# A change to a kernel

A Trainium2 kernel in Tile for eight cores. Each change is traced through the code before it is run; then its result is given, and at the end why.

## The inputs

From the reference program:

~~~python
D_MODEL = 1024
BATCH = 1
SEQ = 1024
DEPTH = 2
GRID_W = 64
CTX_LEN = 256
MLA_HEADS = 8
MLA_NOPE_DIM = 64
MLA_ROPE_DIM = 32
MLA_V_DIM = 64
MLA_Q_RANK = 256
MLA_KV_RANK = 128
MLA_QK_DIM = MLA_NOPE_DIM + MLA_ROPE_DIM
GDN_HEADS = 4
GDN_HEAD_DIM = 128
GDN_WIDTH = GDN_HEADS * GDN_HEAD_DIM
GDN_CONV = 5
GDN_CHUNK = 64
N_DIR = 2
D_MIX = MLA_HEADS * MLA_V_DIM + GDN_WIDTH
D_FF = 4 * D_MODEL
ROPE_THETA = 10000.0
NORM_EPS = 1e-6
Q_BLOCK = 128
IN_SIZES = (MLA_Q_RANK, MLA_KV_RANK, MLA_ROPE_DIM, 3 * GDN_WIDTH, GDN_WIDTH, N_DIR * GDN_HEADS, N_DIR * GDN_HEADS)
D_IN = MLA_Q_RANK + MLA_KV_RANK + MLA_ROPE_DIM + 4 * GDN_WIDTH + 2 * N_DIR * GDN_HEADS
kernel_name = "hybrid_mla_gdn_prefix_dit"
_drawn_inputs = setup_float32
def setup_float32(seed: int = 0) -> dict:
    key = jax.random.key(0)
    ks = jax.random.split(key, 24)
    f32 = jnp.float32
    L = DEPTH
    def nrm(k, shape, scale):
        return jax.random.normal(k, shape, f32) * scale
    def gain(k, shape):
        return 1.0 + 0.02 * jax.random.normal(k, shape, f32)
    dt = jnp.exp(jax.random.uniform(ks[14], (L, N_DIR, GDN_HEADS), f32, math.log(1e-3), math.log(1e-1)))
    return {
        "x": nrm(ks[0], (BATCH, SEQ, D_MODEL), 1.0),
        "c": nrm(ks[1], (BATCH, D_MODEL), 1.0),
        "ctx": nrm(ks[2], (BATCH, CTX_LEN, D_MODEL), 1.0),
        "c_ctx": nrm(ks[3], (D_MODEL,), 1.0),
        "w_ada": nrm(ks[4], (L, D_MODEL, 6 * D_MODEL), 0.5 * D_MODEL ** -0.5),
        "b_ada": nrm(ks[5], (L, 6 * D_MODEL), 0.01),
        "norm1_g": gain(ks[6], (L, D_MODEL)),
        "w_in": nrm(ks[7], (L, D_MODEL, D_IN), D_MODEL ** -0.5),
        "q_a_g": gain(ks[8], (L, MLA_Q_RANK)),
        "w_q_b": nrm(ks[9], (L, MLA_Q_RANK, MLA_HEADS * MLA_QK_DIM), MLA_Q_RANK ** -0.5),
        "kv_a_g": gain(ks[10], (L, MLA_KV_RANK)),
        "w_kv_b": nrm(ks[11], (L, MLA_KV_RANK, MLA_HEADS * (MLA_NOPE_DIM + MLA_V_DIM)), MLA_KV_RANK ** -0.5),
        "conv_w": nrm(ks[12], (L, GDN_CONV, 3 * GDN_WIDTH), GDN_CONV ** -0.5),
        "a_log": jnp.log(jax.random.uniform(ks[13], (L, N_DIR, GDN_HEADS), f32, 1.0, 16.0)),
        "dt_bias": dt + jnp.log(-jnp.expm1(-dt)),
        "gdn_norm_g": gain(ks[15], (L, GDN_HEAD_DIM)),
        "w_out": nrm(ks[16], (L, D_MIX, D_MODEL), D_MIX ** -0.5),
        "norm2_g": gain(ks[17], (L, D_MODEL)),
        "w_ff1": nrm(ks[18], (L, D_MODEL, D_FF), D_MODEL ** -0.5),
        "w_ff2": nrm(ks[19], (L, D_FF, D_MODEL), D_FF ** -0.5),
        "final_norm_g": gain(ks[20], (D_MODEL,)),
    }
def setup_float32(seed=0):
    import zlib
    import numpy as np
    out = dict(_drawn_inputs(seed))
    spreads = {}
    factors = {'ctx': 3.812,
     'c_ctx': 2.847,
     'norm1_g': 8.0,
     'q_a_g': 8.0,
     'kv_a_g': 8.0,
     'gdn_norm_g': 8.0,
     'norm2_g': 4.438,
     'final_norm_g': 2.942}
    for name, (base, spread) in spreads.items():
        noise = np.random.default_rng([zlib.crc32(name.encode()), seed]).standard_normal(out[name].shape)
        drawn = base * np.exp(spread * noise) if base else spread * noise
        out[name] = __import__('jax').numpy.asarray(drawn.astype(out[name].dtype))
    for name, factor in factors.items():
        out[name] = (out[name] * factor).astype(out[name].dtype)
    return out
def setup_inputs():
    return {k: jnp.asarray(v).astype(jnp.bfloat16) for k, v in setup_float32(0).items()}
~~~

## The kernel

This version passes the check below. Parts that the changes do not touch are left out, as marked.

~~~python
from concourse import mybir
import concourse.bass as bass
import numpy as np
from concourse.kernels.custom_comms.mesh import tile_mesh_allgather_device, tile_mesh_alltoall_device
BF = mybir.dt.bfloat16
F32 = mybir.dt.float32
F16 = mybir.dt.float16
AF = mybir.ActivationFunctionType
ALU = mybir.AluOpType
AX = mybir.AxisListType
G = [list(range(8))]
C8 = ("core_a", "core_b", "hbm")
EPS = 1e-6
NW = 9
SETLN = "natural_log_exp_and_others"
SETSI = "silu_and_others"
def input_shard_spec():
    return {
        "x": (None, C8, None),
        "ctx": (None, C8, None),
        "w_ada": (None, None, C8),
        "b_ada": (None, C8),
        "w_q_b": (None, None, C8),
        "w_kv_b": (None, None, C8),
    }
def _consts():
    i = np.arange(128)
    P, Q = i[:, None], i[None, :]
    f16 = [np.eye(128), 60000.0 * np.eye(128), -60000.0 * (P > Q)]
    for bs in (1, 2, 4, 8, 16, 32, 64):
        same = (P // (2 * bs)) == (Q // (2 * bs))
        f16.append(-1.0 * (same & ((P // bs) % 2 == 0) & ((Q // bs) % 2 == 1)))
    f16.append(-1.0 * (((P // 2) == (Q // 2)) & (P % 2 == 1) & (Q % 2 == 0)))
    c16 = np.concatenate([np.asarray(a, np.float16) for a in f16], axis=1)
    c32 = np.concatenate([(P <= Q).astype(np.float32), (P < 4).astype(np.float32), (P >= 4).astype(np.float32)], axis=1)
    dirs = np.tile(np.array([[1.0, 0.0]] * 4 + [[0.0, 1.0]] * 4, np.float32).reshape(1, 16), (128, 1))
    n = np.arange(1024)
    inv = (10000.0 ** (-np.arange(8, dtype=np.float32) / 8)).astype(np.float32)
    ang = np.concatenate([(n // 64)[:, None] * inv, (n % 64)[:, None] * inv], axis=1)
    cs, sn = np.cos(ang).T, np.sin(ang).T
    tab = np.concatenate([cs, cs, sn, sn], axis=0).astype(np.float32)
    return c16, c32, tab, dirs
def kernel(tc, ins, outs):
    nc = tc.nc
    V, A, T, GP, SY = nc.vector, nc.scalar, nc.tensor, nc.gpsimd, nc.sync
    c16_np, c32_np, tab_np, dir_np = _consts()
    c16_d = nc.inline_tensor(c16_np, name="cst16")
    c32_d = nc.inline_tensor(c32_np, name="cst32")
    tab_d = nc.inline_tensor(tab_np, name="ropetab")
    dir_d = nc.inline_tensor(dir_np, name="dirsel")
    tabq_d = nc.inline_tensor((tab_np * np.float32(96.0 ** -0.5)).astype(np.float16), name="ropetabq")
    fence = [None]
    NS = mybir.DependencyInfo(mybir.DependencyClass.NoSync, mybir.DependencyReason.DATA)
    tabops = []
    def to_table(name):
        f = A.preload_act_table_set(name)
        for o in tabops:
            tc.add_manual_dep(f.ins, o.ins.name, NS, reason="table order")
        tabops.clear()
        return f
    def act(out, in_, func, **kw):
        r = A.activation(out, in_, func, **kw)
        if func in (AF.Exp, AF.Ln) and fence[0] is not None:
            tc.add_manual_dep(r.ins, fence[0].ins.name, NS, reason="table order")
            tabops.append(r)
        return r
    with tc.sbuf_pool(name="sb", bufs=1) as P, tc.sbuf_pool(name="wp", bufs=NW) as WP, \
            tc.psum_pool(name="psA", bufs=4) as PA, tc.psum_pool(name="psB", bufs=4) as PB:
        def sb(shape, dt, name, tag=None):
            return P.tile(shape, dt, name=name, tag=tag or name)
        def psa(p, n, dt=F32):
            t = PA.tile([128, 512 if dt == F32 else 1024], dt, name="psa", tag="psa")
            return t[0:p, 0:n]
        def psb(p, n, dt=F32):
            t = PB.tile([128, 512 if dt == F32 else 1024], dt, name="psb", tag="psb")
            return t[0:p, 0:n]
        rowc = sb([28, 128], BF, "rowc")
        A.dma_start(out=rowc[0:8, :], in_=ins["c"][0].rearrange("(k p) -> k p", p=128))
        A.dma_start(out=rowc[8:16, :], in_=ins["c_ctx"][:].rearrange("(k p) -> k p", p=128))
        c16 = sb([128, 11 * 128], F16, "c16")
        A.dma_start(out=c16[:, 0:128], in_=c16_d[:, 0:128])
        A.dma_start(out=rowc[16:28, :], in_=ins["b_ada"][:, :].rearrange("l (k p) -> (l k) p", p=128))
        xl = sb([128, 1024], BF, "xl", "t_snd")
        SY.dma_start(out=xl[:], in_=ins["x"][0])
        xcx = sb([32, 1024], BF, "xcx", "t_osnd")
        SY.dma_start(out=xcx[:], in_=ins["ctx"][0])
        rows = sb([48, 128], BF, "rows")
        cvr = sb([120, 128], BF, "cvr")
        ald = sb([8, 2, 2], BF, "ald")
        c32 = sb([128, 130], F32, "c32")
        tabk = sb([64, 128], F32, "tabk")
        dirt = sb([128, 2], F32, "dirt")
        tabq = sb([64, 1024], F16, "tabq")
        wqs = sb([128, 2, 2, 128], BF, "wqs")
        wkvs = sb([128, 2, 128], BF, "wkvs")
        def wslot():
            return WP.tile([128, 4096], BF, name="w", tag="w")
        stream, gate = [], [None]
        SYNC = mybir.DependencyInfo(mybir.DependencyClass.Sync, mybir.DependencyReason.DATA)
        def wdma(out, in_):
            d = SY.dma_start(out=out, in_=in_)
            if len(stream) >= 3:
                tc.add_manual_dep(d.ins, stream[-3].ins.name, SYNC, reason="bounded prefetch")
            if gate[0] is not None:
                tc.add_manual_dep(d.ins, gate[0][0].ins.name, SYNC, reason="prefetch window")
                gate[0] = (gate[0][0], gate[0][1] - 1) if gate[0][1] > 1 else None
            stream.append(d)
        def load_cols(src, c0, n, extra=None, nsplit=2):
            w = wslot()
            v = w[:].rearrange("p (k c) -> p k c", k=8)
            kk = 8 // nsplit
            for q in range(nsplit):
                wdma(out=v[:, q * kk:(q + 1) * kk, 0:n],
                             in_=src[q * kk * 128:(q + 1) * kk * 128, c0:c0 + n].rearrange("(k p) c -> p k c", p=128))
            if extra is not None:
                e0, en = extra
                wdma(out=v[:, :, n:n + en], in_=src[:, e0:e0 + en].rearrange("(k p) c -> p k c", p=128))
            return v
        def load_ada(l):
            return [load_cols(ins["w_ada"][l], 0, 512), load_cols(ins["w_ada"][l], 512, 256)]
        def load_win(l, then=None):
            s = ins["w_in"][l]
            m = load_cols(s, 0, 416, extra=(2464, 16))
            if then is not None:
                then()
            r = [load_cols(s, 416 + 512 * i, 512) for i in range(3)]
            return r + [m, load_cols(s, 1952, 512)]
        def load_wout(l):
            return [load_cols(ins["w_out"][l], 512 * i, 512) for i in range(2)]
        def load_w1(l):
            return [load_cols(ins["w_ff1"][l], 512 * i, 512) for i in range(8)]
        def load_w2(l):
            r = []
            for i in range(8):
                w = wslot()
                v = w[:].rearrange("p (k c) -> p k c", k=4)
                for q in range(2):
                    wdma(out=v[:, 2 * q:2 * q + 2, :],
                                 in_=ins["w_ff2"][l][i * 512 + q * 256:i * 512 + (q + 1) * 256, :].rearrange("(k p) c -> p k c", p=128))
                r.append(v)
            return r
        wada = load_ada(0)
        GP.dma_start(out=rows[0:16, :], in_=ins["norm1_g"][:, :].rearrange("l (k p) -> (l k) p", p=128))
        GP.dma_start(out=rows[16:32, :], in_=ins["norm2_g"][:, :].rearrange("l (k p) -> (l k) p", p=128))
        GP.dma_start(out=rows[32:40, :], in_=ins["final_norm_g"][:].rearrange("(k p) -> k p", p=128))
        GP.dma_start(out=rows[40:44, :], in_=ins["q_a_g"][:, :].rearrange("l (k p) -> (l k) p", p=128))
        GP.dma_start(out=rows[44:46, :], in_=ins["kv_a_g"][:, :])
        GP.dma_start(out=rows[46:48, :], in_=ins["gdn_norm_g"][:, :])
        pidA = SY.partition_id()
        def small_loads():
            SY.dma_start(out=tabk[:], in_=tab_d[:, bass.ds(pidA * 128, 128)])
            SY.dma_start(out=dirt[:], in_=dir_d[:, bass.ds(pidA * 2, 2)])
            for l in range(2):
                qsrc = ins["w_q_b"][l].rearrange("(k p) c -> p k c", p=128)
                SY.dma_start(out=wqs[:, l, :, 0:32], in_=qsrc[:, :, 64:96])
                SY.dma_start(out=wqs[:, l, :, 32:48], in_=qsrc[:, :, 80:96])
                SY.dma_start(out=wqs[:, l, :, 48:64], in_=qsrc[:, :, 64:80])
                SY.dma_start(out=wqs[:, l, :, 64:128], in_=qsrc[:, :, 0:64])
                SY.dma_start(out=wkvs[:, l, 0:64], in_=ins["w_kv_b"][l][:, 64:128])
                SY.dma_start(out=wkvs[:, l, 64:128], in_=ins["w_kv_b"][l][:, 0:64])
            SY.dma_start(out=c32[:], in_=c32_d[:, :])
        win = load_win(0, small_loads)
        SY.dma_start(out=c16[:, 128:1408], in_=c16_d[:, 128:1408])
        SY.dma_start(out=tabq[:], in_=tabq_d[:, :])
        ident = c16[:, 0:128]
        bigI = c16[:, 128:256]
        negU = c16[:, 256:384]
        def negm(i):
            return c16[:, (3 + i) * 128:(4 + i) * 128]
        negL1 = c16[:, 10 * 128:11 * 128]
        Uf = c32[:, 0:128]
        dsel = c32[0:8, 128:130]
        idb = sb([128, 128], BF, "idb")
        V.tensor_copy(idb[:], ident)
        ones_b = sb([128, 128], BF, "ones_b")
        V.memset(ones_b[:], 1.0)
        ones1024 = sb([128, 128], BF, "ones1024")
        V.memset(ones1024[:], 1.0 / 1024)
        ones256 = sb([128, 128], BF, "ones256")
        V.memset(ones256[:], 1.0 / 256)
        ones128 = sb([128, 128], BF, "ones128")
        V.memset(ones128[:], 1.0 / 128)
        onesf = sb([128, 128], F32, "onesf")
        V.memset(onesf[:], 1.0)
        epst = sb([128, 1], F32, "epst")
        V.memset(epst[:], EPS)
# ... lines 187 to 194 left out
        A.dma_start(out=ald[:, :, 0], in_=ins["a_log"].rearrange("l d h -> (d h) l"))
        A.dma_start(out=ald[:, :, 1], in_=ins["dt_bias"].rearrange("l d h -> (d h) l"))
        A.dma_start(out=cvr[:], in_=ins["conv_w"][:, :, :].rearrange("l t (b p) -> (l t b) p", p=128))
# ... lines 198 to 200 left out
        def ada(l, w):
            ps = psa(128, 12).rearrange("p (m v) -> p m v", v=2)
            for m in range(6):
                wv = w[m // 4]
                mm = m % 4
                for k in range(8):
                    T.matmul(ps[:, m, :], lhsT=wv[:, k, mm * 128:(mm + 1) * 128], rhs=scT[:, :, k],
                             start=(k == 0), stop=(k == 7))
            my = sb([128, 6, 2], F32, "mymod%d" % l)
            V.tensor_tensor(my[:], ps, colc[:, 16 + 6 * l:22 + 6 * l].unsqueeze(2).to_broadcast([128, 6, 2]), ALU.add)
            tile_mesh_allgather_device(tc, mods[l][:].rearrange("p r m v -> p r (m v)"),
                                       my[:].rearrange("p m v -> p (m v)"), "R p f -> S p R f", replica_groups=G, stream="m")
# ... lines 213 to 231 left out
        Vt = sb([128, 10, 65], F16, "Vt")
        GP.memset(Vt[:, :, 64:65], 1.0)
        ebuf = sb([128, 10, 12, 8], F16, "ebuf")
        GP.memset(ebuf[:, 0, :, :], 0.0)
        GP.memset(ebuf[:, 9, :, :], 0.0)
        cvw = sb([128, 120], F32, "cvw")
        nexpa = sb([8, 2], F32, "nexpa")
        dtb = sb([8, 2], F32, "dtb")
        def late_consts():
            cv_ps = psa(128, 120, BF)
            T.transpose(cv_ps, cvr[:, :], idb[0:120, 0:120])
            V.tensor_copy(cvw[:], cv_ps)
            act(nexpa[:], ald[:, :, 0], AF.Exp)
            V.tensor_scalar(nexpa[:], nexpa[:], -1.0, None, ALU.mult)
            V.tensor_copy(dtb[:], ald[:, :, 1])
        def make_diag(l):
            diag = sb([128, 12, 5, 128], BF, "diag", "t_diag")
            for b in range(12):
                for t in range(5):
                    V.tensor_scalar(diag[:, b, t, :], ident, cvw[:, 60 * l + 12 * t + b:60 * l + 12 * t + b + 1], None, ALU.mult)
            return diag
        pidV = V.partition_id()
        pidP = GP.partition_id()
        pidS = A.partition_id()
        def rev(pid, i):
            return i + (pid // 4) * (7 - 2 * i)
        def modv(l, i, v):
            return mods[l][:].rearrange("p r m v -> p (r m) v")[:, 8 * i:8 * i + 8, v]
        def rstd_from(ps_ap, out):
            n = ps_ap.shape
            act(ps_ap, ps_ap, AF.Ln, bias=epst[:, 0:1])
            act(out, ps_ap, AF.Exp, scale=-0.5)
        def norm_mod(l, gcol, ish, isc, N, name):
            sq = sb([128, 8, 160], BF, "sq", "t_sq")
            ss = psa(128, N)
            for hlf in range(2):
                act(sq[:, 4 * hlf:4 * hlf + 4, 0:N], xT[:, 4 * hlf:4 * hlf + 4, 0:N], AF.Square)
                for k in range(4 * hlf, 4 * hlf + 4):
                    T.matmul(ss, lhsT=ones1024[:], rhs=sq[:, k, 0:N], start=(k == 0), stop=(k == 7))
            rstd_from(ss, ss)
            nv = 2 if N == 160 else 1
            am = sb([128, 2, 8], F32, "am")
            for v in range(nv):
                V.scalar_tensor_tensor(am[:, v, :], modv(l, isc, v), 1.0, gcol, ALU.add, ALU.mult)
            xr = sb([128, 8, 160], F32, "xr", "t_xr")
            h = sb([128, 8, 160], F16, "h", "t_h")
            for hlf in range(2):
                V.tensor_tensor(xr[:, 4 * hlf:4 * hlf + 4, 0:N], xT[:, 4 * hlf:4 * hlf + 4, 0:N],
                                ss.unsqueeze(1).to_broadcast([128, 4, N]), ALU.mult)
                for k in range(4 * hlf, 4 * hlf + 4):
                    if k % 2 == 0:
                        V.tensor_scalar(h[:, k, 0:128], xr[:, k, 0:128], am[:, 0, k:k + 1], modv(l, ish, 0)[:, k:k + 1], ALU.mult, ALU.add)
                    else:
                        A.activation(h[:, k, 0:128], xr[:, k, 0:128], AF.Identity, scale=am[:, 0, k:k + 1], bias=modv(l, ish, 0)[:, k:k + 1])
                    if nv == 2:
                        (GP if k % 2 == 0 else V).tensor_scalar(h[:, k, 128:160], xr[:, k, 128:160], am[:, 1, k:k + 1],
                                                                modv(l, ish, 1)[:, k:k + 1], ALU.mult, ALU.add)
            return h
        def mm8(out, wv, c0, n, h, N=160):
            for k in range(8):
                T.matmul(out, lhsT=wv[:, k, c0:c0 + n], rhs=h[:, k, 0:N], start=(k == 0), stop=(k == 7))
        def layer(l, win, diag):
# ... lines 294 to 296 left out
            if l == 1:
                GP.memset(qT[32:34, :], 0.0)
            h = norm_mod(l, cols[:, 8 * l:8 * l + 8], 0, 1, 160, "n1")
            V.tensor_scalar(wm[:, :, 432:448], wm[:, :, 400:416], -1.0, None, ALU.mult)
            V.tensor_copy(wm[:, :, 448:464], wm[:, :, 384:400])
            if l == 0:
                late_consts()
            lat = psb(128, 480).rearrange("p (b t) -> p b t", b=3)
            for b in range(3):
                mm8(lat[:, b, :], wm, b * 128, 128, h)
            lsq = sb([128, 3, 160], BF, "lsq")
            act(lsq[:], lat, AF.Square)
            abp = psb(8, 320).rearrange("p (b t) -> p b t", b=2)
            mm8(abp[:, 0, :], wm, 416, 8, h)
            mm8(abp[:, 1, :], wm, 424, 8, h)
            krp = psb(128, 320).rearrange("p (b t) -> p b t", b=2)
            mm8(krp[0:32, 0, :], wm, 384, 32, h)
            mm8(krp[32:64, 0, :], wm, 432, 32, h)
            lss = psb(128, 320).rearrange("p (b t) -> p b t", b=2)
            T.matmul(lss[:, 0, :], lhsT=ones256[:], rhs=lsq[:, 0, :], start=True, stop=False)
            T.matmul(lss[:, 0, :], lhsT=ones256[:], rhs=lsq[:, 1, :], start=False, stop=True)
            T.matmul(lss[:, 1, :], lhsT=ones128[:], rhs=lsq[:, 2, :], start=True, stop=True)
            gt = sb([8, 2, 160], F32, "gt")
# ... lines 320 to 336 left out
            kpr = sb([32, 8, 160], F16, "kpr")
            tile_mesh_allgather_device(tc, kpr[:], kps[:], "R p f -> S p R f", replica_groups=G, stream="m")
            ge = sb([8, 2, 160], F32, "ge")
            act(ge[:], gt[:], AF.Abs)
            act(ge[:], ge[:], AF.Exp, scale=-1.0)
            act(ge[:], ge[:], AF.Ln, bias=1.0)
            V.scalar_tensor_tensor(gt[:], gt[:], 0.0, ge[:], ALU.max, ALU.add)
            gbs = sb([8, 2, 2, 160], F32, "gbs", "t_cq")
            V.tensor_scalar(gbs[:, 0, 0, :], gt[:, 0, :], nexpa[:, l:l + 1], None, ALU.mult)
            act(gbs[:, 0, 1, :], gt[:, 1, :], AF.Exp, scale=-1.0)
            sfence = to_table(SETSI)
            V.tensor_copy(gbs[:, 1, :, 0:128], gbs[:, 0, :, 0:128][:, :, ::-1])
            V.tensor_copy(gbs[:, 1, :, 128:160], gbs[:, 0, :, 128:160][:, :, ::-1])
            gsel = sb([8, 2, 160], F32, "gsel")
            V.tensor_scalar(gsel[:], gbs[:, 0], dsel[:, 0:1], None, ALU.mult)
            V.scalar_tensor_tensor(gsel[:], gbs[:, 1], dsel[:, 1:2], gsel[:], ALU.mult, ALU.add)
            grc = sb([1, 8, 320], F32, "grc", "t_gbo")
            tile_mesh_alltoall_device(tc, grc[:], gsel[:].rearrange("p b t -> p (b t)"), "R (S a) f -> S a R f", replica_groups=G, stream="g")
            pb = sb([128, 12, 2, 132], F16, "pb", "t_pb")
            for q in range(4):
                ps = psa(128, 480).rearrange("p (b t) -> p b t", b=3)
                for bb in range(3):
                    b = 3 * q + bb
                    mm8(ps[:, bb, :], win[b // 4], (b % 4) * 128, 128, h)
                (V.tensor_copy if q % 2 == 0 else A.copy)(pb[:, 3 * q:3 * q + 3, 0, 2:130], ps[:, :, 0:128])
                (V.tensor_copy if q % 2 == 1 else A.copy)(pb[:, 3 * q:3 * q + 3, 1, 2:34], ps[:, :, 128:160])
            edg = sb([128, 12, 8], F16, "edg")
            GP.tensor_copy(edg[:, :, 0:4].rearrange("p b (r t) -> p b r t", r=2), pb[:, :, :, 2:4])
            GP.tensor_copy(edg[:, :, 4:6], pb[:, :, 0, 128:130])
            GP.tensor_copy(edg[:, :, 6:8], pb[:, :, 1, 32:34])
            tile_mesh_allgather_device(tc, ebuf[:, 1:9].rearrange("p r b e -> p r (b e)"),
                                       edg[:].rearrange("p b e -> p (b e)"), "R p f -> S p R f", replica_groups=G, stream="e")
            sz = sb([128, 4, 160], F16, "sz")
            def silu(out, in_):
                s = A.activation(out, in_, AF.Silu)
                tc.add_manual_dep(s.ins, sfence.ins.name, NS, reason="table order")
                tabops.append(s)
            for q in range(2):
                zp = psa(128, 320).rearrange("p (b t) -> p b t", b=2)
                for bb in range(2):
                    mm8(zp[:, bb, :], win[4], (2 * q + bb) * 128, 128, h)
                silu(sz[:, 2 * q:2 * q + 2, :], zp)
            if l == 0:
                diag = make_diag(0)
            cn = sb([1, 2, 8, 32], F32, "cn", "t_osnd")
            gv = grc[:].rearrange("o r (b t) -> o b r t", b=2)
            V.tensor_scalar(cn[:], gv[:, :, :, 128:160], dirt[0:1, 0:1], None, ALU.mult)
            for j in range(2):
                V.scalar_tensor_tensor(cn[:, j], gv[:, j, ::-1, 128:160], dirt[0:1, 1:2], cn[:, j], ALU.mult, ALU.add)
            gcp = psa(128, 20)
            for j in range(2):
                for s in range(8):
                    T.matmul(gcp[:, 8 * j + s:8 * j + s + 1], lhsT=grc[0:1, s, 160 * j:160 * j + 128], rhs=onesf[0:1, 0:1],
                             start=True, stop=True)
                for c in range(2):
                    T.matmul(gcp[:, 16 + 2 * j + c:17 + 2 * j + c], lhsT=cn[0:1, j, 4 * c:4 * c + 4, :].rearrange("o r t -> o (r t)"),
                             rhs=onesf[0:1, 0:1], start=True, stop=True)
            gcol = sb([128, 2, 10], F32, "gcol")
            gl8 = gcp[:, 0:16].rearrange("p (j s) -> p j s", j=2)
            V.tensor_scalar(gcol[:, :, 2:10], gl8, dirt[:, 0:1], None, ALU.mult)
            V.scalar_tensor_tensor(gcol[:, :, 2:10], gl8[:, :, ::-1], dirt[:, 1:2], gcol[:, :, 2:10], ALU.mult, ALU.add)
            V.tensor_copy(gcol[:, :, 0:2], gcp[:, 16:20].rearrange("p (j c) -> p j c", j=2))
            V.tensor_copy(pb[:, :, :, 0:2],
                          ebuf[:, bass.ds(pidV, 1), :, 4:8].rearrange("p a b (r t) -> p (a b) r t", r=2))
            V.tensor_copy(pb[:, :, 0, 130:132], ebuf[:, bass.ds(pidV + 2, 1), :, 0:2].rearrange("p a b t -> p (a b) t"))
            V.tensor_copy(pb[:, :, 1, 34:36], ebuf[:, bass.ds(pidV + 2, 1), :, 2:4].rearrange("p a b t -> p (a b) t"))
            cq = sb([128, 12, 164], F16, "cq", "t_cq")
            for q in range(4):
                ps = psa(128, 492).rearrange("p (b t) -> p b t", b=3)
                for bb in range(3):
                    b = 3 * q + bb
                    src = pb[:, b].rearrange("p r t -> p (r t)")
                    for t in range(5):
                        T.matmul(ps[:, bb, :], lhsT=diag[:, b, t, :], rhs=src[:, t:t + 164], start=(t == 0), stop=(t == 4))
                silu(cq[:, 3 * q:3 * q + 3, :], ps)
            fence[0] = to_table(SETLN)
# ... lines 413 to 432 left out
            def attention():
# ... lines 434 to 437 left out
                def tokview(b, piece):
                    if piece == 0:
                        return ag4[:, :, b, 128:160]
                    return ag4[:, 4 * (piece - 1):4 * piece, b, 0:128]
                PIECES = ((1, 256, 512), (2, 768, 512), (0, 0, 256))
# ... lines 443 to 531 left out
            steps = attention()
            def pump(n=1):
                for _ in range(n):
                    next(steps, None)
            def c3(ap):
                return ap.rearrange("p (c t) -> p c t", t=128)
            GRP = ((0, 4), (4, 4), (8, 2))
# ... lines 539 to 570 left out
            L = sb([128, 10, 128], F16, "L", "t_h")
            for (c0, n) in GRP:
                et = psa(128, n * 128, F16)
                for c in range(n):
                    T.transpose(c3(et)[:, c, :], E[:, c0 + c, :], ident)
                A.copy(L[:, c0:c0 + n], c3(et))
            pump(6)
            o3 = sb([128, 3, 1280], F16, "o3", "t_pb")
            for i in range(8):
                sP = rcv[:, bass.ds(rev(pidP, i), 1), :].rearrange("p a (j t) -> p (a j) t", j=3)
                GP.tensor_copy(o3[:, :, 32 * i:32 * i + 32], sP[:, :, 128:160])
                s = rcv[:, bass.ds(rev(pidV, i), 1), :].rearrange("p a (j t) -> p (a j) t", j=3)
                arrived = V.tensor_copy(o3[:, :, 256 + 128 * i:384 + 128 * i], s[:, :, 0:128])
            Xt = sb([128, 10, 128], F16, "Xt", "t_cq")
            k3t = sb([128, 3, 10, 128], F16, "k3t", "t_snd")
            kbg, ktl, vbt = k3t[:, 0], k3t[:, 1], k3t[:, 2]
            qd = sb([128, 10, 128], F16, "qd", "t_csq")
            for (c0, n) in ((2, 4), (6, 4), (0, 2)):
                for d0 in range(c0, c0 + n, 2):
                    kq = psa(128, 512).rearrange("p (c j t) -> p c j t", c=2, j=2)
                    for c in range(2):
                        cs = slice((d0 + c) * 128, (d0 + c + 1) * 128)
                        T.matmul(kq[:, c, :, :], lhsT=o3[:, 1, cs], rhs=o3[:, 0:2, cs], start=True, stop=True)
                    for c in range(2):
                        V.scalar_tensor_tensor(L[:, d0 + c], kq[:, c, 1, :], gcol[:, 1, d0 + c:d0 + c + 1],
                                               L[:, d0 + c], ALU.mult, ALU.mult)
                    V.tensor_tensor(dqk[:, d0:d0 + 2], kq[:, :, 0, :], E[:, d0:d0 + 2], ALU.mult)
                idn = ident.unsqueeze(1).to_broadcast([128, n, 128])
                V.tensor_tensor(Lm[:, c0:c0 + n], L[:, c0:c0 + n], negL1.unsqueeze(1).to_broadcast([128, n, 128]), ALU.mult)
                V.tensor_tensor(Xt[:, c0:c0 + n], Lm[:, c0:c0 + n], idn, ALU.add)
                xp_ = psa(128, n * 128)
                for c in range(n):
# ... lines 603 to 611 left out
            def tok_major(c0, n):
                kp = psa(128, n * 128, F16)
                vp = psa(128, n * 128, F16)
                for c in range(n):
                    cs = slice((c0 + c) * 128, (c0 + c + 1) * 128)
                    T.transpose(c3(kp)[:, c, :], o3[:, 1, cs], ident)
                    T.transpose(c3(vp)[:, c, :], o3[:, 2, cs], ident)
                for c in range(n):
                    A.activation(kbg[:, c0 + c], c3(kp)[:, c, :], AF.Identity, scale=bg[:, c0 + c:c0 + c + 1])
                    A.activation(ktl[:, c0 + c], c3(kp)[:, c, :], AF.Identity, scale=etl[:, c0 + c:c0 + c + 1])
                V.tensor_tensor(vbt[:, c0:c0 + n], c3(vp), gcol[:, 1, c0:c0 + n].unsqueeze(2).to_broadcast([128, n, 128]), ALU.mult)
            IGRP = ((2, 4), (6, 4), (0, 2))
            for li in range(1, 7):
                bs = 1 << li
                nb = 128 // (2 * bs)
                Y = Ys[li % 2]
                def half(t, c, s):
                    return t[:, c, :].rearrange("p (n s b) -> p n s b", s=2, b=bs)[:, :, s, :]
                def halves(t, c0, n, s):
                    return t[:, c0:c0 + n, :].rearrange("p c (n s b) -> p (c n) s b", s=2, b=bs)[:, :, s, :]
                mk = negm(li).rearrange("p (n s b) -> p n s b", s=2, b=bs)[:, :, 1, :]
                for (c0, n) in IGRP:
# ... lines 634 to 645 left out
                    if li < 6:
                        zt = psa(128, n * 64)
                        zt3 = zt.rearrange("p (c n b) -> p c n b", n=nb, b=bs)
                        for c in range(n):
                            T.matmul(zt3[:, c], lhsT=Y[:, c0 + c, :], rhs=half(Xt, c0 + c, 0), start=True, stop=False)
                            T.matmul(zt3[:, c], lhsT=ident, rhs=half(Xt, c0 + c, 0), start=False, stop=True)
                        A.copy(halves(Xt, c0, n, 0), zt.rearrange("p (c b) -> p c b", b=bs))
                        if li < 5:
                            GP.memset(halves(Y, c0, n, 1), 0.0)
                    pump(1)
                if li == 2:
                    tok_major(0, 2)
                elif li == 3:
                    tok_major(2, 4)
                elif li == 4:
                    tok_major(6, 4)
                elif li == 5 and l == 0:
                    ada(1, wada1)
            nwT = sb([128, 10, 128], F16, "nwT", "t_rn")
            for (c0, n) in GRP:
                wp_ = psa(128, n * 128)
                for c in range(n):
                    T.matmul(c3(wp_)[:, c, :], lhsT=kbg[:, c0 + c, :], rhs=X[:, c0 + c, :], start=True, stop=True)
                A.mul(nwT[:, c0:c0 + n], c3(wp_), -1.0)
            osnd = sb([128, 8, 160], F16, "osnd", "t_osnd")
            S16 = None
            for c in range(10):
                vp = psa(128, 128)
                T.matmul(vp, lhsT=X[:, c, :], rhs=vbt[:, c, :], start=True, stop=(c == 0))
                if c > 0:
                    T.matmul(vp, lhsT=nwT[:, c, :], rhs=S16[:], start=False, stop=True)
                vn = P.tile([128, 128], F16, name="vn", tag="vn", bufs=2)
                V.tensor_copy(vn[:], vp)
                need_o = c >= 2 or not last
                Sn = P.tile([128, 128], F16, name="S16", tag="S16", bufs=2)
                if c < 9:
                    sp = psa(128, 128)
                    T.matmul(sp, lhsT=ktl[:, c, :], rhs=vn[:], start=True, stop=True)
                    if c == 0:
                        V.tensor_copy(Sn[:], sp)
                    else:
                        V.scalar_tensor_tensor(Sn[:], S16[:], gl[:, c:c + 1], sp, ALU.mult, ALU.add)
                if need_o:
                    op = psa(128, 128)
                    if c > 0:
                        T.matmul(op, lhsT=S16[:], rhs=qd[:, c, :], start=True, stop=False)
                    T.matmul(op, lhsT=vn[:], rhs=dqk[:, c, :], start=(c == 0), stop=True)
                    sc = 128.0 ** -0.5
                    if c >= 2:
                        A.mul(osnd[:, bass.ds(rev(pidS, c - 2), 1), 0:128].rearrange("p a t -> p (a t)"), op, sc)
                    else:
                        for q in range(4):
                            A.mul(osnd[:, bass.ds(rev(pidS, 4 * c + q), 1), 128:160].rearrange("p a t -> p (a t)"),
                                  op[:, 32 * q:32 * q + 32], sc)
                S16 = Sn
                pump(1)
            pump(100)
            N = 128 if last else 160
            pst = sb([128, 4, 640], F32, "pst", "t_gbo")
            orc = pst[:, 0].bitcast(F16).rearrange("p (r t) -> p r t", r=8)
            mix = pst[:, 1].bitcast(F16).rearrange("p (r t) -> p r t", r=8)
# ... lines 707 to 719 left out
            def out_half(ks):
                for m in range(8):
                    for k in ks:
                        T.matmul(ob[m // 3][:, m % 3, :], lhsT=wout[m // 4][:, k, (m % 4) * 128:(m % 4) * 128 + 128], rhs=mix[:, k, 0:N],
                                 start=(k == 0 and m % 3 == 0), stop=(k == 7), skip_group_check=True)
# ... lines 725 to 737 left out
            def resid(m, ps, gi):
                V.scalar_tensor_tensor(xT[:, m, 0:128], ps[:, 0:128], modv(l, gi, 0)[:, m:m + 1], xT[:, m, 0:128], ALU.mult, ALU.add)
                if not last:
                    V.scalar_tensor_tensor(xT[:, m, 128:160], ps[:, 128:160], modv(l, gi, 1)[:, m:m + 1], xT[:, m, 128:160], ALU.mult, ALU.add)
# ... lines 742 to 745 left out
            ft = sb([128, 32, 160], BF, "ft", "t_big1")
            ntile = 3 if N == 160 else 4
            m = 0
            while m < 32:
                nn = min(ntile, 32 - m)
                ps = psa(128, nn * N).rearrange("p (b t) -> p b t", b=nn)
                for bb in range(nn):
                    mm8(ps[:, bb, :], w1[(m + bb) // 4], ((m + bb) % 4) * 128, 128, h2, N)
                rt = P.tile([128, 4, 160], F16, name="rt_", tag="rt_", bufs=2)
                A.activation(rt[:, 0:nn, 0:N], ps, AF.Relu)
                V.tensor_tensor(ft[:, m:m + nn, 0:N], rt[:, 0:nn, 0:N], rt[:, 0:nn, 0:N], ALU.mult)
                m += nn
            ndiag = make_diag(1) if l == 0 else None
            banks = [psb(128, 3 * N if b < 2 else 2 * N).rearrange("p (b t) -> p b t", t=N) for b in range(3)]
            for kt in range(32):
                for m in range(8):
                    T.matmul(banks[m // 3][:, m % 3, :], lhsT=w2[kt // 4][:, kt % 4, m * 128:(m + 1) * 128], rhs=ft[:, kt, 0:N],
                             start=(kt == 0 and m % 3 == 0), stop=(kt == 31), skip_group_check=True)
            for m in range(8):
                resid(m, banks[m // 3][:, m % 3, :], 5)
            return nxt, ndiag
        win1, diag1 = layer(0, win, None)
        layer(1, win1, diag1)
# ... lines 769 to 775 left out
        rstd_from(ss, fr[:])
        yb = sb([128, 8, 128], BF, "yb", "t_osnd")
        for k in range(8):
            V.scalar_tensor_tensor(yb[:, k, :], xT[:, k, 0:128], cols[:, 32 + k:33 + k], fr[:], ALU.mult, ALU.mult)
        yo = sb([128, 1024], BF, "yo", "t_snd")
        for hf in range(2):
            yp = psa(128, 512, BF).rearrange("p (k t) -> p k t", k=4)
            for k in range(4):
                T.transpose(yp[:, k, :], yb[:, 4 * hf + k, :], idb[:])
            A.copy(yo[:, 512 * hf:512 * hf + 512].rearrange("p (k t) -> p k t", k=4), yp)
        for hf in range(2):
            yall = sb([128, 8, 512], BF, "yall%d" % hf, "t_y%d" % hf)
            tile_mesh_allgather_device(tc, yall[:], yo[:, 512 * hf:512 * hf + 512], "R p f -> S p R f", replica_groups=G)
            (SY if hf == 0 else A).dma_start(
                out=outs[0][0, :, 512 * hf:512 * hf + 512].rearrange("(r p) f -> p r f", p=128), in_=yall[:])
~~~

## The check

Each version is built for the chip and then run in the instruction-level simulator with its race detector on. The run must end, and the outputs must be finite and agree with the reference within bounds. A version can fail by a data race, a semaphore race, a deadlock, NaN or inf, wrong values, a read of memory that it has not written, or a refusal by the build. The simulator fills memory that was never written with NaN and refuses most reads of bytes that still belong to an earlier tile. Tile gives a tile its slot at its first write; tiles of one tag take their slots in the order in which the code first writes them, while other ready work may be reordered; a deadlock over slots is found when the kernel is built.

## Change 1, to the kernel above

~~~diff
--- before.py
+++ after.py
@@ -32,21 +32,25 @@
         f16.append(-1.0 * (same & ((P // bs) % 2 == 0) & ((Q // bs) % 2 == 1)))
     f16.append(-1.0 * (((P // 2) == (Q // 2)) & (P % 2 == 1) & (Q % 2 == 0)))
     c16 = np.concatenate([np.asarray(a, np.float16) for a in f16], axis=1)
-    c32 = np.concatenate([(P <= Q).astype(np.float32), (P < 4).astype(np.float32), (P >= 4).astype(np.float32)], axis=1)
+    c32 = np.concatenate([(P <= Q).astype(np.float32), (P < 4).astype(np.float32), (P >= 4).astype(np.float32),
+                          np.eye(128, 8, dtype=np.float32)], axis=1)
+    sh = np.zeros((32, 224), np.float32)
+    sh[np.arange(32), 96 + np.arange(32)] = 1.0
     dirs = np.tile(np.array([[1.0, 0.0]] * 4 + [[0.0, 1.0]] * 4, np.float32).reshape(1, 16), (128, 1))
     n = np.arange(1024)
     inv = (10000.0 ** (-np.arange(8, dtype=np.float32) / 8)).astype(np.float32)
     ang = np.concatenate([(n // 64)[:, None] * inv, (n % 64)[:, None] * inv], axis=1)
     cs, sn = np.cos(ang).T, np.sin(ang).T
     tab = np.concatenate([cs, cs, sn, sn], axis=0).astype(np.float32)
-    return c16, c32, tab, dirs
+    return c16, c32, tab, dirs, sh
 def kernel(tc, ins, outs):
     nc = tc.nc
     V, A, T, GP, SY = nc.vector, nc.scalar, nc.tensor, nc.gpsimd, nc.sync
-    c16_np, c32_np, tab_np, dir_np = _consts()
+    c16_np, c32_np, tab_np, dir_np, sh_np = _consts()
     c16_d = nc.inline_tensor(c16_np, name="cst16")
     c32_d = nc.inline_tensor(c32_np, name="cst32")
     tab_d = nc.inline_tensor(tab_np, name="ropetab")
+    sh_d = nc.inline_tensor(sh_np, name="shiftid")
     dir_d = nc.inline_tensor(dir_np, name="dirsel")
     tabq_d = nc.inline_tensor((tab_np * np.float32(96.0 ** -0.5)).astype(np.float16), name="ropetabq")
     fence = [None]
@@ -87,7 +91,8 @@
         rows = sb([48, 128], BF, "rows")
         cvr = sb([120, 128], BF, "cvr")
         ald = sb([8, 2, 2], BF, "ald")
-        c32 = sb([128, 130], F32, "c32")
+        c32 = sb([128, 138], F32, "c32")
+        shf = sb([32, 224], F32, "shf")
         tabk = sb([64, 128], F32, "tabk")
         dirt = sb([128, 2], F32, "dirt")
         tabq = sb([64, 1024], F16, "tabq")
@@ -149,6 +154,9 @@
         pidA = SY.partition_id()
         def small_loads():
             SY.dma_start(out=tabk[:], in_=tab_d[:, bass.ds(pidA * 128, 128)])
+            SY.dma_start(out=c32[:], in_=c32_d[:, :])
+        def late_loads():
+            SY.dma_start(out=shf[:], in_=sh_d[:, :])
             SY.dma_start(out=dirt[:], in_=dir_d[:, bass.ds(pidA * 2, 2)])
             for l in range(2):
                 qsrc = ins["w_q_b"][l].rearrange("(k p) c -> p k c", p=128)
@@ -158,8 +166,8 @@
                 SY.dma_start(out=wqs[:, l, :, 64:128], in_=qsrc[:, :, 0:64])
                 SY.dma_start(out=wkvs[:, l, 0:64], in_=ins["w_kv_b"][l][:, 64:128])
                 SY.dma_start(out=wkvs[:, l, 64:128], in_=ins["w_kv_b"][l][:, 0:64])
-            SY.dma_start(out=c32[:], in_=c32_d[:, :])
         win = load_win(0, small_loads)
+        late_loads()
         SY.dma_start(out=c16[:, 128:1408], in_=c16_d[:, 128:1408])
         SY.dma_start(out=tabq[:], in_=tabq_d[:, :])
         ident = c16[:, 0:128]
@@ -170,6 +178,7 @@
         negL1 = c16[:, 10 * 128:11 * 128]
         Uf = c32[:, 0:128]
         dsel = c32[0:8, 128:130]
+        id8 = c32[0:8, 130:138]
         idb = sb([128, 128], BF, "idb")
         V.tensor_copy(idb[:], ident)
         ones_b = sb([128, 128], BF, "ones_b")
@@ -244,11 +253,12 @@
             act(nexpa[:], ald[:, :, 0], AF.Exp)
             V.tensor_scalar(nexpa[:], nexpa[:], -1.0, None, ALU.mult)
             V.tensor_copy(dtb[:], ald[:, :, 1])
-        def make_diag(l):
+        def make_diag(l, after):
             diag = sb([128, 12, 5, 128], BF, "diag", "t_diag")
             for b in range(12):
                 for t in range(5):
-                    V.tensor_scalar(diag[:, b, t, :], ident, cvw[:, 60 * l + 12 * t + b:60 * l + 12 * t + b + 1], None, ALU.mult)
+                    d = V.tensor_scalar(diag[:, b, t, :], ident, cvw[:, 60 * l + 12 * t + b:60 * l + 12 * t + b + 1], None, ALU.mult)
+                    tc.add_manual_dep(d.ins, after.ins.name, NS, reason="after the norm")
             return diag
         pidV = V.partition_id()
         pidP = GP.partition_id()
@@ -261,6 +271,7 @@
             n = ps_ap.shape
             act(ps_ap, ps_ap, AF.Ln, bias=epst[:, 0:1])
             act(out, ps_ap, AF.Exp, scale=-0.5)
+        hlast = [None]
         def norm_mod(l, gcol, ish, isc, N, name):
             sq = sb([128, 8, 160], BF, "sq", "t_sq")
             ss = psa(128, N)
@@ -280,7 +291,7 @@
                                 ss.unsqueeze(1).to_broadcast([128, 4, N]), ALU.mult)
                 for k in range(4 * hlf, 4 * hlf + 4):
                     if k % 2 == 0:
-                        V.tensor_scalar(h[:, k, 0:128], xr[:, k, 0:128], am[:, 0, k:k + 1], modv(l, ish, 0)[:, k:k + 1], ALU.mult, ALU.add)
+                        hlast[0] = V.tensor_scalar(h[:, k, 0:128], xr[:, k, 0:128], am[:, 0, k:k + 1], modv(l, ish, 0)[:, k:k + 1], ALU.mult, ALU.add)
                     else:
                         A.activation(h[:, k, 0:128], xr[:, k, 0:128], AF.Identity, scale=am[:, 0, k:k + 1], bias=modv(l, ish, 0)[:, k:k + 1])
                     if nv == 2:
@@ -301,6 +312,7 @@
             V.tensor_copy(wm[:, :, 448:464], wm[:, :, 384:400])
             if l == 0:
                 late_consts()
+                diag = make_diag(0, hlast[0])
             lat = psb(128, 480).rearrange("p (b t) -> p b t", b=3)
             for b in range(3):
                 mm8(lat[:, b, :], wm, b * 128, 128, h)
@@ -350,8 +362,16 @@
             gsel = sb([8, 2, 160], F32, "gsel")
             V.tensor_scalar(gsel[:], gbs[:, 0], dsel[:, 0:1], None, ALU.mult)
             V.scalar_tensor_tensor(gsel[:], gbs[:, 1], dsel[:, 1:2], gsel[:], ALU.mult, ALU.add)
-            grc = sb([1, 8, 320], F32, "grc", "t_gbo")
-            tile_mesh_alltoall_device(tc, grc[:], gsel[:].rearrange("p b t -> p (b t)"), "R (S a) f -> S a R f", replica_groups=G, stream="g")
+            gtp = psb(128, 32).rearrange("p (s j) -> p s j", j=4)
+            for j in range(2):
+                T.matmul(gtp[:, :, j], lhsT=gsel[:, j, 0:128], rhs=id8, start=True, stop=True)
+                T.matmul(gtp[0:32, :, 2 + j], lhsT=gsel[:, j, 128:160], rhs=id8, start=True, stop=True)
+            gsn = sb([128, 8, 4], F32, "gsn")
+            GP.memset(gsn[:], 0.0)
+            V.tensor_copy(gsn[:, :, 0:2], gtp[:, :, 0:2])
+            V.tensor_copy(gsn[0:32, :, 2:4], gtp[0:32, :, 2:4])
+            grv = sb([128, 8, 4], F32, "grv")
+            tile_mesh_alltoall_device(tc, grv[:], gsn[:], replica_groups=G, stream="g")
             pb = sb([128, 12, 2, 132], F16, "pb", "t_pb")
             for q in range(4):
                 ps = psa(128, 480).rearrange("p (b t) -> p b t", b=3)
@@ -376,26 +396,18 @@
                 for bb in range(2):
                     mm8(zp[:, bb, :], win[4], (2 * q + bb) * 128, 128, h)
                 silu(sz[:, 2 * q:2 * q + 2, :], zp)
-            if l == 0:
-                diag = make_diag(0)
-            cn = sb([1, 2, 8, 32], F32, "cn", "t_osnd")
-            gv = grc[:].rearrange("o r (b t) -> o b r t", b=2)
-            V.tensor_scalar(cn[:], gv[:, :, :, 128:160], dirt[0:1, 0:1], None, ALU.mult)
-            for j in range(2):
-                V.scalar_tensor_tensor(cn[:, j], gv[:, j, ::-1, 128:160], dirt[0:1, 1:2], cn[:, j], ALU.mult, ALU.add)
-            gcp = psa(128, 20)
-            for j in range(2):
-                for s in range(8):
-                    T.matmul(gcp[:, 8 * j + s:8 * j + s + 1], lhsT=grc[0:1, s, 160 * j:160 * j + 128], rhs=onesf[0:1, 0:1],
-                             start=True, stop=True)
-                for c in range(2):
-                    T.matmul(gcp[:, 16 + 2 * j + c:17 + 2 * j + c], lhsT=cn[0:1, j, 4 * c:4 * c + 4, :].rearrange("o r t -> o (r t)"),
-                             rhs=onesf[0:1, 0:1], start=True, stop=True)
             gcol = sb([128, 2, 10], F32, "gcol")
-            gl8 = gcp[:, 0:16].rearrange("p (j s) -> p j s", j=2)
-            V.tensor_scalar(gcol[:, :, 2:10], gl8, dirt[:, 0:1], None, ALU.mult)
-            V.scalar_tensor_tensor(gcol[:, :, 2:10], gl8[:, :, ::-1], dirt[:, 1:2], gcol[:, :, 2:10], ALU.mult, ALU.add)
-            V.tensor_copy(gcol[:, :, 0:2], gcp[:, 16:20].rearrange("p (j c) -> p j c", j=2))
+            gview = grv[:].rearrange("p s j -> p j s")
+            V.tensor_scalar(gcol[:, :, 2:10], gview[:, 0:2, :], dirt[:, 0:1], None, ALU.mult)
+            V.scalar_tensor_tensor(gcol[:, :, 2:10], gview[:, 0:2, ::-1], dirt[:, 1:2], gcol[:, :, 2:10], ALU.mult, ALU.add)
+            cn = sb([32, 2, 8], F32, "cn")
+            V.tensor_scalar(cn[:], gview[0:32, 2:4, :], dirt[0:32, 0:1], None, ALU.mult)
+            V.scalar_tensor_tensor(cn[:], gview[0:32, 2:4, ::-1], dirt[0:32, 1:2], cn[:], ALU.mult, ALU.add)
+            cn4 = cn[:].rearrange("p j (c q) -> p j c q", q=4)
+            gcp = psb(128, 4).rearrange("p (j c) -> p j c", j=2)
+            for q in range(4):
+                T.matmul(gcp, lhsT=shf[:, 96 - 32 * q:224 - 32 * q], rhs=cn4[:, :, :, q], start=(q == 0), stop=(q == 3))
+            V.tensor_copy(gcol[:, :, 0:2], gcp)
             V.tensor_copy(pb[:, :, :, 0:2],
                           ebuf[:, bass.ds(pidV, 1), :, 4:8].rearrange("p a b (r t) -> p (a b) r t", r=2))
             V.tensor_copy(pb[:, :, 0, 130:132], ebuf[:, bass.ds(pidV + 2, 1), :, 0:2].rearrange("p a b t -> p (a b) t"))
@@ -583,7 +595,8 @@
                 arrived = V.tensor_copy(o3[:, :, 256 + 128 * i:384 + 128 * i], s[:, :, 0:128])
             Xt = sb([128, 10, 128], F16, "Xt", "t_cq")
             k3t = sb([128, 3, 10, 128], F16, "k3t", "t_snd")
-            kbg, ktl, vbt = k3t[:, 0], k3t[:, 1], k3t[:, 2]
+            vbt, kbg, ktl = k3t[:, 0], k3t[:, 1], k3t[:, 2]
+            vk = k3t[:, 0:2]
             qd = sb([128, 10, 128], F16, "qd", "t_csq")
             for (c0, n) in ((2, 4), (6, 4), (0, 2)):
                 for d0 in range(c0, c0 + n, 2):
@@ -661,35 +674,43 @@
                     tok_major(6, 4)
                 elif li == 5 and l == 0:
                     ada(1, wada1)
-            nwT = sb([128, 10, 128], F16, "nwT", "t_rn")
+            UW = sb([128, 10, 2, 128], F16, "UW", "t_gbo")
+            nM = sb([128, 10, 128], F16, "nM", "t_rn")
+            Qp = E
+            for c0 in range(0, 10, 2):
+                up = psa(128, 512).rearrange("p (c j t) -> p c j t", c=2, j=2)
+                for c in range(2):
+                    T.matmul(up[:, c, :, :], lhsT=X[:, c0 + c, :], rhs=vk[:, :, c0 + c, :], start=True, stop=True)
+                (A.copy if c0 % 4 == 0 else V.tensor_copy)(UW[:, c0:c0 + 2], up)
+            pump(1)
             for (c0, n) in GRP:
-                wp_ = psa(128, n * 128)
+                mp_ = psa(128, n * 128)
+                qp_ = psa(128, n * 128)
                 for c in range(n):
-                    T.matmul(c3(wp_)[:, c, :], lhsT=kbg[:, c0 + c, :], rhs=X[:, c0 + c, :], start=True, stop=True)
-                A.mul(nwT[:, c0:c0 + n], c3(wp_), -1.0)
+                    T.matmul(c3(mp_)[:, c, :], lhsT=UW[:, c0 + c, 1, :], rhs=ktl[:, c0 + c, :], start=True, stop=True)
+                A.mul(nM[:, c0:c0 + n], c3(mp_), -1.0)
+                for c in range(n):
+                    T.matmul(c3(qp_)[:, c, :], lhsT=UW[:, c0 + c, 1, :], rhs=dqk[:, c0 + c, :], start=True, stop=True)
+                V.tensor_tensor(Qp[:, c0:c0 + n], qd[:, c0:c0 + n], c3(qp_), ALU.subtract)
+                pump(1)
             osnd = sb([128, 8, 160], F16, "osnd", "t_osnd")
             S16 = None
             for c in range(10):
-                vp = psa(128, 128)
-                T.matmul(vp, lhsT=X[:, c, :], rhs=vbt[:, c, :], start=True, stop=(c == 0))
-                if c > 0:
-                    T.matmul(vp, lhsT=nwT[:, c, :], rhs=S16[:], start=False, stop=True)
-                vn = P.tile([128, 128], F16, name="vn", tag="vn", bufs=2)
-                V.tensor_copy(vn[:], vp)
                 need_o = c >= 2 or not last
-                Sn = P.tile([128, 128], F16, name="S16", tag="S16", bufs=2)
+                Sn = P.tile([128, 128], F16, name="S16", tag="S16", bufs=3)
                 if c < 9:
                     sp = psa(128, 128)
-                    T.matmul(sp, lhsT=ktl[:, c, :], rhs=vn[:], start=True, stop=True)
+                    T.matmul(sp, lhsT=ktl[:, c, :], rhs=UW[:, c, 0, :], start=True, stop=(c == 0))
                     if c == 0:
                         V.tensor_copy(Sn[:], sp)
                     else:
+                        T.matmul(sp, lhsT=nM[:, c, :], rhs=S16[:], start=False, stop=True)
                         V.scalar_tensor_tensor(Sn[:], S16[:], gl[:, c:c + 1], sp, ALU.mult, ALU.add)
                 if need_o:
                     op = psa(128, 128)
+                    T.matmul(op, lhsT=UW[:, c, 0, :], rhs=dqk[:, c, :], start=True, stop=(c == 0))
                     if c > 0:
-                        T.matmul(op, lhsT=S16[:], rhs=qd[:, c, :], start=True, stop=False)
-                    T.matmul(op, lhsT=vn[:], rhs=dqk[:, c, :], start=(c == 0), stop=True)
+                        T.matmul(op, lhsT=S16[:], rhs=Qp[:, c, :], start=False, stop=True)
                     sc = 128.0 ** -0.5
                     if c >= 2:
                         A.mul(osnd[:, bass.ds(rev(pidS, c - 2), 1), 0:128].rearrange("p a t -> p (a t)"), op, sc)
@@ -755,7 +776,7 @@
                 A.activation(rt[:, 0:nn, 0:N], ps, AF.Relu)
                 V.tensor_tensor(ft[:, m:m + nn, 0:N], rt[:, 0:nn, 0:N], rt[:, 0:nn, 0:N], ALU.mult)
                 m += nn
-            ndiag = make_diag(1) if l == 0 else None
+            ndiag = make_diag(1, hlast[0]) if l == 0 else None
             banks = [psb(128, 3 * N if b < 2 else 2 * N).rearrange("p (b t) -> p b t", t=N) for b in range(3)]
             for kt in range(32):
                 for m in range(8):
@@ -785,6 +806,6 @@
             A.copy(yo[:, 512 * hf:512 * hf + 512].rearrange("p (k t) -> p k t", k=4), yp)
         for hf in range(2):
             yall = sb([128, 8, 512], BF, "yall%d" % hf, "t_y%d" % hf)
-            tile_mesh_allgather_device(tc, yall[:], yo[:, 512 * hf:512 * hf + 512], "R p f -> S p R f", replica_groups=G)
+            tile_mesh_allgather_device(tc, yall[:], yo[:, 512 * hf:512 * hf + 512], "R p f -> S p R f", replica_groups=G, stream="ma"[hf])
             (SY if hf == 0 else A).dma_start(
                 out=outs[0][0, :, 512 * hf:512 * hf + 512].rearrange("(r p) f -> p r f", p=128), in_=yall[:])
~~~

### Trace

1. The diff in order.
 - `_consts`: `c32` grows to 138 columns; `sh` [32,224] is new.
 - Loads: `c32` moves earlier; `shf`, `dirt`, `wqs` and `wkvs` move to `late_loads`, after `load_win`.
 - `id8` is `c32[0:8, 130:138]`.
 - `make_diag` takes `after` and moves up in layer 0, tag `t_diag`.
 - Gates: `gtp` (psb), `gsn` and `grv` [128,8,4] F32 replace `grc`; `cn` becomes [32,2,8]; `gcp` (psb) uses `shf`.
 - `k3t` is reordered to vbt, kbg, ktl, with view `vk`.
 - The scan: `UW` (tag `t_gbo`), `nM` (tag `t_rn`), `Qp = E`; `vn` goes; `S16` has bufs=3.
 - The last gathers take streams "m" and "a".

2. Constants. `(P <= Q)` gives 128 columns, `(P < 4)` and `(P >= 4)` one each, and the eye 8: 138, matching the tile. `dsel` stays 128:130 and `id8` is the 8x8 identity. `shf` is written by its DMA before any read. The unit of row i is in column 96+i; slices run from 96:224 (q=0) to 0:128 (q=3), inside 224.

3. Does moving the loads leave a read before its write? `late_loads()` is called at once after `win = load_win(...)`, before `layer`, so `dirt`, `wqs`, `wkvs` and `shf` are all written in program order before their consumers, and Tile adds the waits. Slots of tag `w`: 2 for `wada` and 5 for `win`, 7 of 9, so the SY queue is not stuck behind a full pool. This closes.

4. `make_diag(0, hlast[0])`. `cvw` is written by `late_consts()` one line earlier, and `hlast[0]` is set by `norm_mod` (last at k=6). The edge goes from each later V instruction to an earlier V instruction, the same direction as `act` uses for its fence, so there is no cycle. For layer 1, `make_diag(1, hlast[0])` is traced in layer 0 after its norms. The old diag's readers, the conv matmuls, precede it. Whether another `t_diag` tile is in the left-out lines cannot be seen.

5. Gate transposes. `gtp[:, :, j]` gets `gsel[:, j, 0:128]` (K=8, M=128) times `id8` (N=8), so `gtp[p,s,j] = gsel[s,j,p]`. The second writes 32 partitions, columns 2+j. All four matmuls carry start=True in one bank. Does a later start wipe an earlier result? By the Trainium skill's PSUM page, `first_mm` clears the bits and not the data, and nothing accumulates here. The copies read only `[:, :, 0:2]` and `[0:32, :, 2:4]`, exactly the written parts. `GP.memset(gsn[:], 0.0)` fills the rest in SBUF, so the send reads no unwritten bytes, and GPSIMD does not touch PSUM.

6. The exchange. Destination S formerly received row S of `gsel`; now it receives `gsn[:, S, :]`, the same row with tokens on partitions. The call omits the pattern argument. Its default is not printed; shapes [128,8,4] both sides fit a per-rank middle axis, as `osnd` [128,8,160] has. Nothing printed contradicts it, but this rests on the library.

7. `gview[p,j,s]` is `grv[p,s,j]`. Columns 2:10 of `gcol` take s or reversed s by `dirt`, as `gl8` did. For context, `cn4[i,j,c,q]` is rank 4c+q. The slice `96-32q` puts row i in column 96+i-(96-32q) = 32q+i. For q=0, rank 4c goes to partitions 0-31; q=3, rank 4c+3 to 96-127. The old code laid `(r t)` for r in 4c..4c+3 in the same order. The four matmuls add zeros elsewhere; start is only at q=0, with no other group between in that bank. The values match.

8. The algebra of the scan. Old: vn = X^T vb - (X^T kb) S. With U = `UW[:,c,0]` and W = `UW[:,c,1]`, `vk[:, :, c, :]` gives vbt then kbg, in the order of the new unpacking; N=256 per chunk and two chunks are 512 fp32, one bank. State: ktl^T vn = ktl^T U - (W^T ktl)^T S; `mp_` has lhsT=W, rhs=ktl, and `nM` is its negative. Output: S^T qd + vn^T dqk = U^T dqk + S^T(qd - W^T dqk), which is `Qp`. c=0: stop at the first matmul and a plain copy. c=5: U term starts, S term stops. c=9: no state update; the output reads S16 from c=8. Signs and transposes agree; the only change is fp16 rounding of `nM` and `Qp`, of the order of that of `vn`.

9. Do the wider reads meet unwritten columns? `Qp` reads `qd[:, 0:10]`, while the old loop never read `qd[:,0]`, nor `qd[:,1]` in the last layer. The writes of `qd` are left out (lines 603 to 611). The loop above them covers (2,4), (6,4), (0,2), all ten chunks, and the printed `dqk` writes there have no `last` branch. `ktl[:,9]` is written by `tok_major(6, 4)`. No failure is shown.

10. `Qp = E`. The last printed reads of `E` are the `dqk` multiplies, earlier in program order, and Tile orders the overwrite after them. E's tag is not printed, so a tile of that tag first written in between, which would have to wait for the slot, cannot be excluded; this remains a residual risk.

11. `UW` needs 5120 bytes in `t_gbo`; `pst` there needs 10240. `pst` comes after the scan's last read of `UW`, so the slot passes on in order. `nM` has the size and place of `nwT`. `S16` with three slots only relaxes reuse. `mp_` and `qp_` hold two of four psa slots, as `kp` and `vp` in `tok_major` do. Extra `pump` calls advance the generator earlier; `pump(100)` still drains it. Attention is partly left out.

12. Space: about 1.5 KiB is added (`shf` 896, smaller tiles, `S16` 256) and `vn`'s 512 bytes go; the total cannot be formed. The final gathers write separate tags `t_y0` and `t_y1` from disjoint halves of `yo`, so streams "m" and "a" share no bytes; stream bookkeeping is the library's.

13. Weighing: the visible arithmetic and indices agree and no unordered access was found. The riskiest new access is the write of `Qp` into `E`; the printed line `V.tensor_tensor(dqk[...], ..., E[...], ALU.mult)`, earlier in program order, closes it as far as the code shows. A stale or unwritten read through hidden tags is the main alternative. The forecast is a pass.

Verdict before the run: it passes the check (chance of passing: 77 in 100).

### Result

The version passed the check.

## Why change 1 passed

A near version read memory that it had not written, or went out of bounds:

~~~text
concourse.bass_interp.WorkerFailure: Worker process crashed during simulation: 2 (exit code 1), 3 (exit code 1), 6 (exit code 1), 7 (exit code 1), 8 (exit code 1)
Worker 2 raised RuntimeError: Attempt to read data for sbuf tensor gsn_524 (id: 65) accessed memory that's partially uninitialized
(The other workers' errors are in this exception's `raised`, and on stderr.)
~~~

From that version to this one:

~~~diff
--- before.py
+++ after.py
@@ -368,4 +368,5 @@
                 T.matmul(gtp[0:32, :, 2 + j], lhsT=gsel[:, j, 128:160], rhs=id8, start=True, stop=True)
             gsn = sb([128, 8, 4], F32, "gsn")
+            GP.memset(gsn[:], 0.0)
             V.tensor_copy(gsn[:, :, 0:2], gtp[:, :, 0:2])
             V.tensor_copy(gsn[0:32, :, 2:4], gtp[0:32, :, 2:4])
~~~

The place that the near version breaks is the send buffer `gsn`, shape [128, 8, 4]. Two copies fill it: `V.tensor_copy(gsn[:, :, 0:2], gtp[:, :, 0:2])` on all partitions, and `V.tensor_copy(gsn[0:32, :, 2:4], gtp[0:32, :, 2:4])` on partitions 0 to 31 only. Columns 2:4 on partitions 32 to 127 get nothing from them: 96 x 8 x 2 = 1536 elements.

`tile_mesh_alltoall_device(tc, grv[:], gsn[:], ...)` reads the whole tile. `GP.memset(gsn[:], 0.0)` writes those elements first. The near version lacks only that line, and its message names `gsn_524` as "partially uninitialized". The deciding rule comes from the check and that message: unwritten bytes may as a rule not be read by such an exchange, even if their values are never used. Here the padding is not used: after the exchange the context path reads only `gview[0:32, 2:4, :]` and its reversed form.

The memset is on GPSIMD and the copies on VectorE; they write some of the same bytes, and Tile orders them by the recorded write-after-write dependency.

The index and algebra rewrites agree with the printed code. `shf[:, 96 - 32 * q:224 - 32 * q]` puts row i at partition 32q+i, and `Qp`, `nM` and `UW` restate the old recurrence.

On a chip. No chip run of this version is shown, and a pass in the simulator leaves that open.

The trace in hindsight. The forecast was right. Step 5 decided it: it noted that the two copies fill only part of `gsn` and that the memset fills the rest before the send, which is what the near version's message confirms. Step 13 ranked the write of `Qp` into `E` above it as the riskiest access.

No step that the verdict rests on is false. Step 8 is incomplete where it calls the fp16 rounding of `nM` and `Qp` the only change: `UW` is fp16 too, so U is now rounded where `vn` was before.

The pass settles, in the simulator, the doubts of step 6 (the default pattern of the all-to-all), step 9 (`qd` for chunks 0 and 1), step 10 (the tag of `E`) and step 12 (space and the streams). Steps 4, 9, 10 and 11 rested in part on left-out lines, and step 6 on an unprinted library default.

To carry over. When an exchange is reshaped so that its send tile is padded, count the elements that the copies write against the whole slice that the collective reads; padding that no receiver uses must still be written first.
